# A change to a kernel

A Trainium2 kernel in raw Bass. Each change is traced through the code before it is run; then its result is given, and at the end why.

## The inputs

From the reference program:

~~~python
D_MODEL = 1024
BATCH = 1
SEQ = 512
DEPTH = 2
DEC_BATCH = 8
DEC_SEQ = 4
PAST_LEN = 2048
PAGE_SIZE = 128
D_MIX = D_MODEL
H_A = 4
DK_A = 128
DV_A = 128
CONV_W = 4
DELTA_CHUNK = 64
H_B = 4
HD_B = 64
DILATED = ((128, 1), (512, 4), (2048, 16))
MAX_WINDOW = 2048
WIN_STEPS = 128
BLK = 128
H_C = 4
DC = 32
DV_C = 2 * DC
NUM_BUCKETS = 32
REL_MAX_DIST = 2048
H_BIAS = H_B + H_C
D_FF = 2816
EPS = 1e-6
A_QK = H_A * DK_A
A_V = H_A * DV_A
A_CONV_CH = 2 * A_QK + A_V
A_Z = A_V
B_W = H_B * HD_B
C_QK = H_C * 2 * DC
C_V = H_C * DV_C
PROJ_SPLITS = (A_CONV_CH, A_CONV_CH + A_Z, A_CONV_CH + A_Z + H_A, A_CONV_CH + A_Z + 2 * H_A,
               A_CONV_CH + A_Z + 2 * H_A + 3 * B_W)
D_IN = PROJ_SPLITS[-1] + 2 * C_QK + C_V
kernel_name = 'hybrid_delta_dilated_diff_decoder_step'
~~~

The reference program's inputs, by name, type and shape:

~~~text
x_prompt: float32 [1, 512, 1024]
x_sample: float32 [8, 4, 1024]
state_delta: float32 [2, 8, 4, 128, 128]
state_conv: float32 [2, 8, 3, 1536]
cache_win_k: float32 [2, 8, 2048, 4, 64]
cache_win_v: float32 [2, 8, 2048, 4, 64]
cache_k: float32 [2, 160, 128, 4, 64]
cache_v: float32 [2, 160, 128, 4, 64]
page_table: int32 [8, 16]
w_in: float32 [2, 1024, 3592]
conv_w: float32 [2, 4, 1536]
a_log: float32 [2, 4]
dt_bias: float32 [2, 4]
a_norm_w: float32 [2, 128]
lambda_q1: float32 [2, 32]
lambda_k1: float32 [2, 32]
lambda_q2: float32 [2, 32]
lambda_k2: float32 [2, 32]
c_norm_w: float32 [2, 64]
rel_bias: float32 [32, 8]
w_out: float32 [2, 1024, 1024]
norm_ffn1: float32 [2, 1024]
w1_gate: float32 [2, 1024, 2816]
w1_up: float32 [2, 1024, 2816]
w1_down: float32 [2, 2816, 1024]
norm_mix: float32 [2, 1024]
norm_ffn2: float32 [2, 1024]
w2_gate: float32 [2, 1024, 2816]
w2_up: float32 [2, 1024, 2816]
w2_down: float32 [2, 2816, 1024]
final_norm: float32 [1024]
~~~

## The kernel

This version passes the check below. Parts that the changes do not touch are left out, as marked.

~~~python
from contextlib import ExitStack
import numpy as np
import concourse.bass as bass
from concourse import mybir
F32 = mybir.dt.float32
I32 = mybir.dt.int32
U32 = mybir.dt.uint32
ACT = mybir.ActivationFunctionType
ALU = mybir.AluOpType
AX = mybir.AxisListType.X
ds = bass.ds
D, DEPTH, FF, EPS = 1024, 2, 2816, 1e-6
SEQ, NB_S, T_S = 512, 8, 4
NS = NB_S * T_S
NT = SEQ + NS
HALF = NT // 2
KD = D // 128
NF = FF // 128
NH, DK, CONV_CH, CONV_W = 4, 128, 1536, 4
D_IN = 3592
BA_COL, BC_COL = 2048, 2056
NZ = 28
PAST, PAGE, PAGES, POOL_PAGES = 2048, 128, 16, 160
U_TAB = 2304
U_MAX = PAST + T_S - 1
NEG = -1.0e30
RING = 4
# ... lines 28 to 30 left out
    at, where = 0, {}
# ... lines 32 to 37 left out
def constant_arrays():
# ... lines 39 to 62 left out
    b4, hh, mm, tt = p // 32, p // 8 % 4, p // 4 % 2, p % 4
# ... lines 64 to 88 left out
    e[32] = np.where(count > 0, np.log(np.maximum(count, 1)), NEG)
    e[33] = np.where(dist >= 0, 0.0, NEG)
    pick = np.zeros((2, 8), np.float32)
    pick[0, :4] = 1.0
# ... lines 93 to 113 stand in the diff
    with ExitStack() as ctx:
        def sb(name, *shape, dt=F32):
            return ctx.enter_context(nc.sbuf_tensor(name, [128, *shape], dt))
        xT = sb("residual", KD, NT)
        hT = sb("normed_or_mixed", KD, NT)
        work = sb("hidden_or_projected", NZ * NT)
        wslot = sb("weight_slots", 2, 2048)
        strips = sb("prompt_bias", 8, SEQ)
# ... lines 122 to 125 left out
        vtok = sb("values_by_token", 5, 512)
# ... lines 127 to 129 left out
        lay_conv = sb("layer_conv", 48)
# ... lines 131 to 139 left out
        ps = ctx.enter_context(nc.psum_tensor("banks", [128, 8, 512], F32))
        flat = ps[:, :, :].rearrange("p b n -> p (b n)")
        def C(name, rows=128):
            lo, hi = where[name]
            return con[0:rows, lo:hi]
        def carve(tensor, start, *shape):
            n = int(np.prod(shape))
            v = tensor[:, start:start + n]
            if len(shape) == 2:
                v = v.rearrange("p (a b) -> p a b", a=shape[0])
            if len(shape) == 3:
                v = v.rearrange("p (a b c) -> p a b c", a=shape[0], b=shape[1])
            return v, start + n
# ... lines 153 to 167 left out
        y_rows, _ = carve(work, 0, 5, D)
# ... lines 169 to 178 left out
        at = 0
        k_rows, at = carve(arena, at, 5, 512)
        conv_tail, at = carve(arena, at, 12, 27)
        conv_out, at = carve(arena, at, CONV_CH)
        conv_in, at = carve(arena, at, CONV_CH)
        xs, at = carve(arena, at, 12, 8, 7)
        cvt, at = carve(arena, at, 2, NT)
        sq, at = carve(arena, at, 2, NT)
        rn, at = carve(arena, at, 2, NT)
        assert at <= 9900
        at = 0
# ... lines 190 to 193 left out
        gc, at = carve(arena, at, 4)
        kde, at = carve(arena, at, 4)
        ecol, at = carve(arena, at, 4)
        bege, at = carve(arena, at, 4)
        assert at <= 9900
        at = 0
        t = {}
        t["st"] = arena[:, 0:4096].rearrange("p (h b v) -> p h b v", h=4, b=8)
        at = 4096
# ... lines 203 to 208 left out
        sgc, at = carve(arena, at, 4)
        skde, at = carve(arena, at, 4)
        secol, at = carve(arena, at, 4)
        sbege, at = carve(arena, at, 4)
        assert at <= 9900
        vblk = carve(work, 0, 8, 128)[0], carve(work, 1024, 8, 128)[0]
        dead = 16 * NT
        c_rows, at = carve(work, 0, RING, 4, 256)
        c_kt, at = carve(work, at, 2, 2, 512)
        c_s, at = carve(work, at, PAST + NS)
        assert at <= dead
        b_rows, at = carve(work, 0, 2, 8, 256)
# ... lines 221 to 226 stand in the diff
        c_mx, start = carve(arena, at, 4)
        c_pt, at = carve(arena, start, 17, 64)
        qc_all, qend = arena[:, at:at + 1152], at + 1152
        b_pt, at = carve(arena, start, 9, 128)
        qb_all, at = arena[:, at:at + 2176], at + 2176
        at = max(qend, at)
        cv_rows, v_end = carve(arena, at, RING, 4, 256)
        bv_rows, v_end2 = carve(arena, at, 2, 8, 256)
        assert max(v_end, v_end2) <= 9900
# ... lines 236 to 248 left out
        p_pt, at = carve(arena, at, 2, 4, 128)
        p_mx, at = carve(arena, at, 2, 8)
# ... lines 251 to 255 left out
        def alone(eng):
            eng.sem_inc(s["passed"], 1)
        def window_block(blk):
            return (128 * blk, 128) if blk < 4 else (512 + 96 * (blk - 4), 96)
        def half(bank, h):
            return ps[:, bank + h, 0:HALF]
        def both(bank):
            return ps[:, bank:bank + 2, 0:HALF]
# ... lines 264 to 270 left out
        def _(sp):
            def ld(dst, src, name, inc=16):
                return sp.dma_start(dst, src).then_inc(s[name], inc)
# ... lines 274 to 294 left out
            for pg in range(4):
                src = bass.AP(tensor=A["page_table"].tensor, offset=pg, ap=[[0, 32], [4, 32]])
# ... lines 297 to 300 left out
            for h in range(8):
                src = bass.AP(tensor=scratch.tensor, offset=h * U_TAB + U_MAX - 384 - 127, ap=[[1, 128], [1, SEQ]])
# ... lines 303 to 310 left out
                   bass.AP(tensor=scratch.tensor, offset=off, ap=[[0, 8], [U_TAB, 4], [1, PAST + T_S]]), "in_rows")
            def load_gate(l, w, f, slot):
                for i, name in enumerate((f"w{w + 1}_gate", f"w{w + 1}_up")):
                    dst = wslot[:, slot, 1024 * i:1024 * i + 1024].rearrange("p (k n) -> p k n", k=KD)
                    src = A[name][ds(l, 1), :, ds(f * 128, 128)].rearrange("l (k p) n -> p (l k) n", p=128)
                    ld(dst, src, f"w_loaded{slot}")
            def load_down(l, w, o, slot):
                dst = wslot[:, slot, 0:11 * 128].rearrange("p (k n) -> p k n", k=11)
                src = A[f"w{w + 1}_down"][ds(l, 1), slot * 1408:slot * 1408 + 1408, ds(o * 128, 128)]
                ld(dst, src.rearrange("l (k p) n -> p (l k) n", p=128), f"w_loaded{slot}", 32)
            def load_wide(l, name, col, slot):
                dst = wslot[:, slot, :].rearrange("p (k n) -> p k n", k=KD)
                src = A[name][ds(l, 1), :, ds(col, 256)].rearrange("l (k p) n -> p (l k) n", p=128)
                ld(dst, src, f"w_loaded{slot}", 32)
            def ffn_loads(l, w):
# ... lines 326 to 332 left out
                with sp.Fori(1, 11) as j:
                    for slot in range(2):
                        sp.wait_ge(s["gu_done"], it * 22 + j * 2 + slot - 1)
                        load_gate(l, w, j * 2 + slot, slot)
                for slot in range(2):
                    sp.wait_ge(s["gu_done"], it * 22 + 21 + slot)
                    load_down(l, w, 0, slot)
                with sp.Fori(1, 8) as o:
                    for slot in range(2):
# ... lines 342 to 353 stand in the diff
                        load_wide(l, "w_in", j * 512 + slot * 256, slot)
                with sp.Fori(4, 7) as j:
                    for slot in range(2):
                        sp.wait_ge(s["proj_done"], l * 28 + 4 * j + 2 * slot - 2)
                        load_wide(l, "w_in", j * 512 + slot * 256 + 8, slot)
                for slot in range(2):
                    sp.wait_ge(s["proj_done"], l * 28 + 26 + 2 * slot)
                    load_wide(l, "w_out", slot * 256, slot)
                sp.wait_ge(s["state_done"], l * 5 + 5)
                for h in range(NH):
                    ld(t["st"][:, h], A["state_delta"][ds(l, 1), :, h].rearrange("l b k v -> k (l b) v"), "st_in")
                def load_window(name, dst, n, slot, sem):
                    rows = A[name][ds(l, 1), ds(n, 1)].rearrange("l b p h d -> (l b p) (h d)")
# ... lines 367 to 385 left out
        def _(gp):
            def st(dst, src, name):
                return gp.dma_start(dst, src).then_inc(s[name], 16)
            with gp.Fori(0, DEPTH) as l:
# ... lines 390 to 403 left out
                def load_chunk(name, n):
                    tag, dst = ("ck", c_rows) if name == "cache_k" else ("cv", cv_rows)
                    gp.wait_ge(s[tag + "_free"], l * 32 + n + 1)
                    alone(gp)
                    rows = A[name].rearrange("l n (k r) h d -> (l n k) (r h d)", r=4)
# ... lines 409 to 438 left out
        def _(pe):
# ... lines 440 to 446 left out
            def turn(out, in_, rows=128):
                return pe.transpose(out, in_, ident[0:rows, 0:rows])
# ... lines 449 to 511 left out
            def project(l):
# ... lines 513 to 533 left out
                for b in range(5):
                    n = 128 if b < 4 else NS
                    a = 2 + 2 * (b % 2)
                    if b >= 2:
                        pe.wait_ge(s["rows_a"], l * 5 + b - 1)
                        pe.wait_ge(s["rows_v"], l * 5 + b - 1)
                    for i, tile in enumerate((18, 19, 20, 21, 24, 25, 26, 27)):
                        mm = turn(ps[0:n, a + i // 4, 128 * (i % 4):128 * (i % 4) + 128], z[:, tile, 128 * b:128 * b + n])
                    mm.then_inc(s["rows_mm"], 1)
                pe.wait_ge(s["conv_tail"], l + 1)
                pe.wait_ge(s["rows_v"], l * 5 + 4)
# ... lines 545 to 555 stand in the diff
                for h in range(2):
                    mm = pe.matmul(half(2 * (u % 2), h), ones, sqb[:, u % 2, h * HALF:(h + 1) * HALF],
                                   start=True, stop=True)
                mm.then_inc(s["gmm"], 1)
            def chunk(l, c):
                it = l * 4 + c
                pe.wait_ge(s["staged"], it + 1)
                for h in range(NH):
                    turn(ps[:, 0, 128 * h:128 * h + 128], m["kc"][:, h, :])
# ... lines 565 to 687 left out
            def group_c(l, g):
                G = l * 2 + g
# ... lines 690 to 714 left out
                mm.then_inc(s["csn"], 1)
                pe.wait_ge(s["comb"], G + 1)
                for blk in range(16):
                    pe.matmul(ps[:, blk // 8, 64 * (blk % 8):64 * (blk % 8) + 64], c_s[:, 128 * blk:128 * blk + 128],
                              comb[:, :], start=True, stop=True)
                pe.matmul(ps[0:NS, 2, 0:64], c_s[:, PAST:PAST + NS], comb[:, :], start=True, stop=True).then_inc(s["cpt_mm"], 1)
                pe.wait_ge(s["cpt_sb"], G + 1)
# ... lines 722 to 737 stand in the diff
                    pe.wait_ge(s["bkt_a"], l * 8 + b + 1)
                    pe.wait_ge(s["bkt_v"], l * 8 + b + 1)
                    for pair in range(2):
                        for i, n in ((0, 512), (1, 384)):
                            mm = pe.matmul(ps[:, i, 0:n], qb_of(b, pair), b_kt[:, b % 2, pair, 512 * i:512 * i + n],
                                           start=b == 0 and pair == 0, stop=b == 7 and pair == 1)
                    mm.then_inc(s["bs_mm"], 1)
                for b in range(NB_S):
# ... lines 746 to 758 left out
                for b in range(NB_S):
                    for pair in range(2):
                        mm = pe.matmul(ps[:, 2, 0:NS], qb_of(b, pair), z[:, 18 + pair, SEQ:NT],
                                       start=b == 0 and pair == 0, stop=b == 7 and pair == 1)
                mm.then_inc(s["bsn"], 1)
                pe.wait_ge(s["bp"], l + 1)
                for blk in range(8):
                    lo, n = window_block(blk)
                    turn(flat[0:n, 128 * blk:128 * blk + 128], b_s[:, lo:lo + n])
                turn(ps[0:NS, 2, 0:128], b_s[:, KEYS_B:KEYS_B + NS]).then_inc(s["bpt_mm"], 1)
# ... lines 769 to 783 stand in the diff
                        pe.wait_ge(s["p_max"], l * 32 + u - 1)
                    for mp in range(maps(u)):
                        tq, tk, lo, n = qk_of(u, mp)
# ... lines 787 to 789 left out
                    mm.then_inc(s["p_mm"], 1)
                def turned(u):
                    pe.wait_ge(s["p_soft"], l * 32 + u + 1)
# ... lines 793 to 814 left out
            def w_out(l):
                pe.wait_ge(s["gdone"], l * 14 + 16)
                for o in range(8):
                    slot = o // 2 % 2
                    pe.wait_ge(s[f"w_loaded{slot}"], (l * 47 + 26 + o // 4 + 1) * 32)
                    if o >= 4:
                        pe.wait_ge(s["x_out"], l * 8 + o - 3)
# ... lines 822 to 825 left out
                                           hT[:, k, h * HALF:(h + 1) * HALF], start=k == 0, stop=k == KD - 1)
                    mm.then_inc(s["out_done"], 1)
            with pe.Fori(0, DEPTH) as l:
# ... lines 829 to 836 stand in the diff
                            square_sums(l * 14 + base + j * 2, u, C("ones"), sq)
                with pe.Fori(0, 4) as c:
                    chunk(l, c)
                sample_chunk(l)
                with pe.Fori(0, 2) as j:
                    for u in range(2):
                        square_sums(l * 14 + 8 + j * 2, u, C("ones"), sq2)
                with pe.Fori(0, 2) as g:
# ... lines 845 to 863 left out
        def _(act):
# ... lines 865 to 867 left out
            def copy(out, in_, scale=1.0):
                return act.activation(out, in_, ACT.Copy, scale=scale)
# ... lines 870 to 874 left out
            def norm(n):
                act.wait_ge(s["x_new"], n + 1)
                for k in range(KD):
                    act.activation(hT[:, k, :], xT[:, k, :], ACT.Square).then_inc(s["sq_done"], 1)
                act.wait_ge(s["ssq_done"], n + 1)
                act.activation(tok(gated[:, 0, :]), both(0), ACT.Sqrt, bias=eps, scale=1.0 / D).then_inc(s["rms"], 1)
            def ffn(l, w):
                it = l * 2 + w
                with act.Fori(0, 11) as j:
                    for slot in range(2):
# ... lines 885 to 896 stand in the diff
                act.drain()
                act.activation(spa[:, :, :], spa[:, :, :], ACT.Ln, bias=one).then_inc(s["soft"], 1)
                for b in range(5):
                    n = 128 if b < 4 else NS
                    act.wait_ge(s["rows_mm"], l * 5 + b + 1)
                    a = 3 + 2 * (b % 2)
                    copy(k_rows[0:n, b, 256:512], ps[0:n, a, 0:256])
# ... lines 904 to 914 stand in the diff
                    act.activation(sqb[:, u, :], src(u), ACT.Square).then_inc(s["gsq"], 1)
                for u in range(2):
# ... lines 917 to 924 stand in the diff
                it = l * 4 + c
                act.wait_ge(s["state_done"], l * 5 + c + 1)
                for i, name in enumerate(("qc", "kc", "vc")):
                    last = copy(m[name][:, :, :], z[:, 4 * i:4 * i + 4, ds(c * 128, 128)])
                last.then_inc(s["staged"], 1)
                act.wait_ge(s["dt_arg"], it + 1)
# ... lines 931 to 936 left out
                for h in range(NH):
# ... lines 938 to 940 left out
                    last = copy(m["VB"][:, h, :], ps[:, 1, hs], m["bB"][:, h, 0:1])
# ... lines 942 to 950 left out
            def sample_chunk(l):
                act.wait_ge(s["state_done"], l * 5 + 5)
                for i, name in enumerate(("qc", "kc", "vc")):
                    last = copy(t[name][:, :, :], z[:, 4 * i:4 * i + 4, SEQ:NT])
# ... lines 955 to 961 left out
                for h in range(NH):
# ... lines 963 to 965 left out
                    last = copy(t["VB"][0:NS, h, :], ps[0:NS, 1, hs], t["bB"][0:NS, h, 0:1])
# ... lines 967 to 970 left out
                copy(t["WQ"][:, :, :, 0:4], ps[:, 7, 0:128].rearrange("p (h b t) -> p h b t", h=4, b=8)).then_inc(s["x_act"], 1)
            def group_c(l, g):
                G = l * 2 + g
                for n in range(16):
                    act.wait_ge(s["ck_free"], G * 16 + n + 5)
                    act.wait_ge(s["cs_mm"], G * 16 + n + 1)
                    copy(c_kt[:, n % 2, 0, :], ps[:, 4 + 2 * (n % 2), :]).then_inc(s["kt_a"], 1)
                act.wait_ge(s["c_max"], G + 1)
                act.activation(c_s[:, :], c_s[:, :], ACT.Exp, bias=c_mx[:, 1:2], accum_out=c_mx[:, 2:3]).then_inc(s["c_exp"], 1)
# ... lines 980 to 985 stand in the diff
                    act.wait_ge(s["bs_mm"], l * 8 + b + 1)
                    copy(b_kt[:, b % 2, 0, :], flat[:, 2048:2048 + KEYS_B]).then_inc(s["bkt_a"], 1)
                act.wait_ge(s["b_max"], l + 1)
                act.activation(b_s[:, :], b_s[:, :], ACT.Exp, bias=c_mx[:, 1:2], accum_out=c_mx[:, 2:3]).then_inc(s["b_exp"], 1)
                act.wait_ge(s["bpt_mm"], l + 1)
# ... lines 991 to 996 stand in the diff
                        wid = 128 * (u % 4 + 1)
                        act.wait_ge(s["p_max"], l * 32 + u + 1)
                        for mp in range(maps(u)):
                            row = p_s[:, u % 2, mp, 0:wid]
                            last = act.activation(row, row, ACT.Exp, bias=p_mx[:, u % 2, 2 + mp:3 + mp],
                                                  accum_out=p_mx[:, u % 2, 4 + mp:5 + mp])
                        last.then_inc(s["p_exp"], 1)
# ... lines 1004 to 1042 left out
        def _(dve):
# ... lines 1044 to 1046 left out
            stt = dve.scalar_tensor_tensor
# ... lines 1048 to 1054 left out
            for i in range(2):
                for l in range(DEPTH):
                    last = dve.reduce_sum(small[:, 16 + 2 * i + l:17 + 2 * i + l], lam_prod[:, i, 32 * l:32 * l + 32], AX)
# ... lines 1058 to 1106 left out
            def ffn(l, w):
                it = l * 2 + w
                with dve.Fori(0, 11) as j:
                    for slot in range(2):
                        dve.wait_ge(s["silu"], it * 22 + j * 2 + slot + 1)
                        dst = hidden[:, ds(j * 2 + slot, 1), :].rearrange("p a (h n) -> p (a h) n", h=2)
                        dve.tensor_tensor(dst, tok(gated[:, slot, :]), both(4 * slot + 2), ALU.mult).then_inc(s["gu_free"], 1)
                with dve.Fori(0, 4) as j:
                    for u in range(2):
                        dve.wait_ge(s["down_done"], it * 8 + j * 2 + u + 2)
# ... lines 1117 to 1128 stand in the diff
                dve.drain()
# ... lines 1130 to 1140 stand in the diff
                    a = 2 + 2 * (b % 2)
                    cp(k_rows[0:n, b, 0:256], ps[0:n, a, 0:256])
                    cp(vtok[0:n, b, 0:256], ps[0:n, a, 256:512]).then_inc(s["rows_a"], 1)
                dve.wait_ge(s["soft"], l + 1)
# ... lines 1145 to 1178 stand in the diff
                return ps[:, bank, 0:256].rearrange("p (h n) -> p h n", h=2)
            def chunk(l, c):
                it = l * 4 + c
                cp(m["gB"][:, :, :], over(gdec[:, ds(c, 1), :].rearrange("p a h -> p (a h)"), 128))
                cp(m["bB"][:, :, :], over(beta[:, ds(c, 1), :].rearrange("p a h -> p (a h)"), 128)).then_inc(s["gb"], 1)
                dve.wait_ge(s["decay_mm"], it + 1)
# ... lines 1185 to 1188 left out
                dve.tensor_tensor(kde[:, :], four(2)[:, :, 127], gc[:, :], ALU.subtract).then_inc(s["dt_arg"], 1)
# ... lines 1190 to 1224 left out
                for h in range(NH):
                    last = stt(m["S"][:, h, :], m["S"][:, h, :], m["eG"][:, h, 127:128], ps[:, 4, 128 * h:128 * h + 128],
                               ALU.mult, ALU.add)
                last.then_inc(s["state_done"], 1)
            def sample_chunk(l):
# ... lines 1230 to 1239 left out
                dve.tensor_tensor(skde[q, :], ps[q, 4, 4:8], sgc[q, :], ALU.subtract).then_inc(s["x_dt"], 1)
# ... lines 1241 to 1264 left out
                for h in range(NH):
                    last = t["eG"][:, h, :].rearrange("p (b t) -> p b t", b=8)[:, :, 3]
# ... lines 1267 to 1287 left out
            def group_c(l, g):
                G = l * 2 + g
                scale = 32 ** -0.5
                for pair in range(2):
                    for quad in range(4):
                        h2, mp = quad // 2, quad % 2
                        rows = slice(32 * quad, 32 * quad + 32)
                        off = 128 * pair + (2 * pair + h2) * 8 + mp * 4
                        dst = qc_all.rearrange("p (b x) -> p b x", b=4)[rows, :, off:off + 4]
                        src = z[rows, 22 + pair, ds(g * 16 + SEQ, 16)].rearrange("p (b t) -> p b t", b=4)
                        last = cp(dst, src)
# ... lines 1299 to 1303 left out
                dve.wait_ge(s["csn"], G + 1)
                stt(c_s[:, 0:PAST], flat[:, 0:PAST], scale, bias_c[:, 0:PAST], ALU.mult, ALU.add)
                stt(c_s[:, PAST:PAST + NS], ps[:, 4, 0:NS], scale, bias_cn[:, ds(g, 1), :].rearrange("p a n -> p (a n)"),
                    ALU.mult, ALU.add)
                dve.drain()
                dve.reduce_max(c_mx[:, 0:1], c_s[:, :], AX)
                dve.drain()
                dve.tensor_scalar(c_mx[:, 1:2], c_mx[:, 0:1], -1.0, None, ALU.mult).then_inc(s["c_max"], 1)
                dve.wait_ge(s["c_exp"], G + 1)
# ... lines 1313 to 1324 stand in the diff
                scale = 64 ** -0.5
                dve.memset(qb_all, 0.0)
                dve.drain()
                for pair in range(2):
                    for h2 in range(2):
                        rows = slice(64 * h2, 64 * h2 + 64)
                        off = 128 * pair + (2 * pair + h2) * 4
                        dst = qb_all.rearrange("p (b x) -> p b x", b=8)[rows, :, off:off + 4]
                        last = cp(dst, z[rows, 16 + pair, SEQ:NT].rearrange("p (b t) -> p b t", b=8))
                last.then_inc(s["bq"], 1)
                for b in range(NB_S):
                    dve.wait_ge(s["bk_free"], l * 8 + b + 3)
                    dve.wait_ge(s["bs_mm"], l * 8 + b + 1)
                    cp(b_kt[:, b % 2, 1, :], flat[:, 3072:3072 + KEYS_B]).then_inc(s["bkt_v"], 1)
                dve.wait_ge(s["bsn"], l + 1)
                stt(b_s[:, 0:KEYS_B], flat[:, 0:KEYS_B], scale, bias_b[:, :], ALU.mult, ALU.add)
                stt(b_s[:, KEYS_B:KEYS_B + NS], ps[:, 2, 0:NS], scale, bias_bn[:, :], ALU.mult, ALU.add)
                dve.drain()
                dve.reduce_max(c_mx[:, 0:1], b_s[:, :], AX)
                dve.drain()
                dve.tensor_scalar(c_mx[:, 1:2], c_mx[:, 0:1], -1.0, None, ALU.mult).then_inc(s["b_max"], 1)
                dve.wait_ge(s["b_exp"], l + 1)
# ... lines 1347 to 1358 stand in the diff
                def logits(u):
                    par, wid, n = u % 2, 128 * (u % 4 + 1), maps(u)
                    dve.wait_ge(s["p_mm"], l * 32 + u + 1)
                    if u >= 2:
                        dve.wait_ge(s["ppt_mm"], l * 32 + u - 1)
                    scale = (64 if u < 16 else 32) ** -0.5
                    for mp in range(n):
                        stt(p_s[:, par, mp, 0:wid], ps[:, 2 * par + mp, 0:wid], scale, strips[:, u // 4, SEQ - wid:SEQ],
# ... lines 1367 to 1370 left out
                    dve.tensor_scalar(p_mx[:, par, 2:2 + n], p_mx[:, par, 0:n], -1.0, None, ALU.mult).then_inc(s["p_max"], 1)
                def weights(u):
# ... lines 1373 to 1377 left out
                    last = dve.tensor_scalar(p0, p0, p_mx[:, par, 6:7], None, ALU.mult)
                    if n == 2:
                        dve.tensor_scalar(p_mx[:, par, 5:6], p_mx[:, par, 7:8], lam, -1.0, ALU.mult, ALU.mult)
                        dve.drain()
                        last = stt(p0, p1, p_mx[:, par, 5:6], p0, ALU.mult, ALU.add)
                    last.then_inc(s["p_soft"], 1)
                def result(u):
                    head = u // 4
                    rows = slice(64 * (head % 2), 64 * (head % 2) + 64)
# ... lines 1387 to 1396 left out
            with dve.Fori(0, DEPTH) as l:
# ... lines 1398 to 1400 left out
                cp(lay_rows[:, :], key_rows[:, ds(l, 1), :].rearrange("p l n -> p (l n)"))
                cp(ea, a_log_c[:, ds(l * 4, 4)])
                cp(dtb, dt_c[:, ds(l * 4, 4)])
                cp(lay_ba[:, :, :], all_ba[:, ds(l, 1)].rearrange("p l k n -> p (l k) n"))
                dve.drain()
                dve.tensor_scalar(sign, C("m1"), lam, -1.0, ALU.mult, ALU.mult)
                dve.tensor_tensor(cnorm, lay_norm[:, 25:26], C("oml")[:, ds(l, 1)], ALU.mult)
                dve.drain()
# ... lines 1409 to 1414 stand in the diff
                    for u in range(2):
                        inverse_root(l * 14 + j * 2, u, rn)
                        q = tile_of(z, j * 2 + u)
                        stt(q, q, DK ** -0.5, rn[:, u, :], ALU.mult, ALU.mult).then_inc(s["gdone"], 1)
                with dve.Fori(0, 2) as j:
                    for u in range(2):
                        inverse_root(l * 14 + 4 + j * 2, u, rn)
                        k = tile_of(z, j * 2 + u + 4)
                        dve.tensor_tensor(k, k, rn[:, u, :], ALU.mult).then_inc(s["gdone"], 1)
# ... lines 1424 to 1436 left out
                        dve.tensor_tensor(o, o, tile_of(z, j * 2 + u + 12), ALU.mult).then_inc(s["gdone"], 1)
# ... lines 1438 to 1449 left out
                    dve.tensor_tensor(tok(xT[:, o, :]), tok(xT[:, o, :]), both(2 * (o % 4)), ALU.add).then_inc(s["x_out"], 1)
# ... lines 1451 to 1468 left out
def kernel(**inputs):
# ... lines 1470 to 1474 left out
    given.update(consts=consts, buckets=buckets, pick=pick)
# ... lines 1476 to 1481 left out
    scratch = nc.dram_tensor("bias_tables", (8, U_TAB), F32, kind="Internal").ap()
# ... lines 1483 to 1485 left out
~~~

## The check

Each version is built for the chip and then run in the instruction-level simulator with its race detector on. The run must end, and the outputs must be finite and agree with the reference within bounds. A version can fail by a data race, a semaphore race, a deadlock, NaN or inf, wrong values, a read of memory that it has not written, or a refusal by the build. The simulator fills memory that was never written with NaN and refuses most reads of bytes that still belong to an earlier tile.

## Change 1, to the kernel above

~~~diff
--- before.py
+++ after.py
@@ -93,21 +93,21 @@
     pick[1, 4:] = 1.0
     return c, e, pick
 SIGNALS = (
-    "b_exp", "b_max", "b_out", "ba_mm", "ba_sb", "bege", "bk_free", "bk_in0", "bk_in1", "bkt_a", "bkt_v",
-    "bp", "bpt_mm", "bpt_sb", "bq", "bs_mm", "bsn", "bv_free", "bv_in0", "bv_in1", "c_exp", "c_group_done",
-    "c_max", "ck_free", "ck_in0", "ck_in1", "ck_in2", "ck_in3", "comb", "conv_acc", "conv_done", "conv_in",
-    "conv_in_mm", "conv_rows", "conv_rows_mm", "conv_tail", "cpt_mm", "cpt_sb", "cq", "cs_mm", "csn",
-    "cv_free", "cv_in0", "cv_in1", "cv_in2", "cv_in3", "decay_mm", "delta_out", "down_done", "down_free",
-    "down_half", "dt_arg", "exp_done", "gb", "gdone", "gmm", "gsq", "gsqrt", "gu_done", "gu_free", "h_done",
-    "in_bias", "in_const", "in_lam", "in_pages", "in_rows", "in_strip", "in_vec", "in_x", "kkqk", "kt_a",
-    "kt_v", "kv_done", "lam_exp", "lam_sums", "layer_vecs", "m_mm", "m_sb", "mu_mm", "nw_sb", "o_mm",
-    "out_done", "p_exp", "p_max", "p_mm", "p_out", "p_soft", "passed", "po_mm", "ppt_mm", "ppt_sb", "proj_a",
-    "proj_done", "proj_v", "rms", "rows_a", "rows_mm", "rows_out", "rows_v", "s_mm", "setup_ev", "setup_mm",
-    "silu", "soft", "sq_done", "ssq_done", "st_in", "st_new", "st_out", "staged", "state_done", "t_mm",
-    "t_up", "table_out", "tm_mm", "tokm", "u_up", "vn_mm", "vn_sb", "w_loaded0", "w_loaded1", "w_mm",
-    "x_act", "x_bege", "x_decay", "x_dt", "x_gb", "x_kkqk", "x_lt", "x_m", "x_mu", "x_new", "x_nw", "x_o",
-    "x_out", "x_qe", "x_s", "x_so", "x_t", "x_u", "x_vb", "x_vn", "x_vnsb", "x_w", "x_ws", "y_mm", "y_out",
-    "y_rows",
+    "b_exp", "b_max", "b_out", "b_pv", "b_pv_mm", "ba_mm", "ba_sb", "bege", "bk_free", "bk_in0", "bk_in1",
+    "bkt_a", "bkt_v", "bp", "bpt_mm", "bpt_sb", "bq", "bs_mm", "bsn", "bv_free", "bv_in0", "bv_in1", "c_exp",
+    "c_group_done", "c_max", "c_pv", "c_pv_mm", "ck_free", "ck_in0", "ck_in1", "ck_in2", "ck_in3", "comb",
+    "conv_acc", "conv_done", "conv_in", "conv_in_mm", "conv_rows", "conv_rows_mm", "conv_tail", "cpt_mm",
+    "cpt_sb", "cq", "cs_mm", "csn", "cv_free", "cv_in0", "cv_in1", "cv_in2", "cv_in3", "decay_mm",
+    "delta_out", "down_done", "down_free", "down_half", "dt_arg", "exp_done", "gb", "gdone", "gmm", "gsq",
+    "gsqrt", "gu_done", "gu_free", "h_done", "in_bias", "in_const", "in_lam", "in_pages", "in_rows",
+    "in_strip", "in_vec", "in_x", "kkqk", "kt_a", "kt_v", "kv_done", "lam_exp", "lam_sums", "layer_vecs",
+    "m_mm", "m_sb", "mu_mm", "nw_sb", "o_mm", "out_done", "p_exp", "p_max", "p_mm", "p_out", "p_soft",
+    "passed", "po_mm", "ppt_mm", "ppt_sb", "proj_a", "proj_done", "proj_v", "rms", "rows_a", "rows_mm",
+    "rows_out", "rows_v", "s_mm", "setup_ev", "setup_mm", "silu", "soft", "sq_done", "ssq_done", "st_in",
+    "st_new", "st_out", "staged", "state_done", "t_mm", "t_up", "table_out", "tm_mm", "tokm", "u_up",
+    "vn_mm", "vn_sb", "w_loaded0", "w_loaded1", "w_mm", "x_act", "x_bege", "x_decay", "x_dt", "x_gb",
+    "x_kkqk", "x_lt", "x_m", "x_mu", "x_new", "x_nw", "x_o", "x_out", "x_qe", "x_s", "x_so", "x_t", "x_u",
+    "x_vb", "x_vn", "x_vnsb", "x_w", "x_ws", "y_mm", "y_out", "y_rows",
 )
 def trunk(nc, A, O, scratch):
     where, n_const = columns()
@@ -221,6 +221,8 @@
         b_kt, at = carve(work, at, 2, 2, KEYS_B)
         b_s, at = carve(work, at, KEYS_B + NS)
         assert at <= dead
+        pv_rows, at = carve(work, RING * 1024, 8, 256)
+        assert RING * 1024 == 2 * 8 * 256
         sq2, at = carve(arena, 0, 2, NT)
         rn2, at = carve(arena, at, 2, NT)
         comb, at = carve(arena, at, 64)
@@ -342,12 +344,12 @@
                         sp.wait_ge(s["down_half" if slot == 0 else "down_done"], it * 8 + o + 1)
                         load_down(l, w, o, slot)
             with sp.Fori(0, DEPTH) as l:
+                sp.wait_ge(s["x_new"], l * 3 + 1)
+                ld(conv_in[0:24, :], A["state_conv"][ds(l, 1)].rearrange("l b j c -> (l b j) c"), "conv_in")
                 ffn_loads(l, 0)
                 for slot in range(2):
                     sp.wait_ge(s["down_half" if slot == 0 else "down_done"], l * 16 + 8 + 1)
                     load_wide(l, "w_in", slot * 256, slot)
-                sp.wait_ge(s["x_new"], l * 3 + 2)
-                ld(conv_in[0:24, :], A["state_conv"][ds(l, 1)].rearrange("l b j c -> (l b j) c"), "conv_in")
                 with sp.Fori(1, 4) as j:
                     for slot in range(2):
                         sp.wait_ge(s["proj_done"], l * 28 + 4 * j + 2 * slot - 2)
@@ -545,11 +547,6 @@
                 for c in range(12):
                     mm = turn(ps[0:27, 5 + c // 4, 128 * (c % 4):128 * (c % 4) + 128], conv_tail[:, c, :])
                 mm.then_inc(s["conv_rows_mm"], 1)
-                pe.wait_ge(s["conv_in"], (l + 1) * 16)
-                alone(pe)
-                for c in range(12):
-                    mm = turn(ps[:, 1, 24 * c:24 * c + 24], conv_in[0:24, 128 * c:128 * c + 128], 24)
-                mm.then_inc(s["conv_in_mm"], 1)
             def square_sums(base, u, ones, sqb):
                 pe.wait_ge(s["gsq"], base + u + 1)
                 pe.wait_ge(s["gsqrt"], base + u + 1)
@@ -722,16 +719,21 @@
                 for n in range(16):
                     b, kc = n // 4, n % 4
                     pe.wait_ge(s[f"cv_in{n % RING}"], (G * 4 + n // RING + 1) * 16)
+                    out = ps[0:16, 4 + b // 2, 256 * (b % 2):256 * (b % 2) + 256]
                     if kc == 0:
-                        for pair in range(2):
-                            pe.matmul(ps[:, 4 + pair, 8 * b:8 * b + 8], vtok[0:NS, 4, 256 + 128 * pair:384 + 128 * pair],
-                                      c_pt[0:NS, 16, 16 * b + 8 * pair:16 * b + 8 * pair + 8], start=True, stop=False)
+                        alone(pe)
+                        pe.matmul(out, c_pt[0:NS, 16, 16 * b:16 * b + 16], vtok[0:NS, 4, 256:512], start=True, stop=False)
                     for pg in range(4):
-                        for pair in range(2):
-                            mm = pe.matmul(ps[:, 4 + pair, 8 * b:8 * b + 8], cv_rows[:, n % RING, pg, 128 * pair:128 * pair + 128],
-                                           c_pt[:, 4 * kc + pg, 16 * b + 8 * pair:16 * b + 8 * pair + 8],
-                                           start=False, stop=kc == 3 and pg == 3)
+                        mm = pe.matmul(out, c_pt[:, 4 * kc + pg, 16 * b:16 * b + 16], cv_rows[:, n % RING, pg, :],
+                                       start=False, stop=kc == 3 and pg == 3)
                     mm.then_inc(s["cv_free"], 1)
+                pe.wait_ge(s["c_pv"], G + 1)
+                alone(pe)
+                for b in range(4):
+                    for pair in range(2):
+                        mm = turn(ps[:, 6, 32 * b + 16 * pair:32 * b + 16 * pair + 16],
+                                  pv_rows[0:16, b, 128 * pair:128 * pair + 128], 16)
+                mm.then_inc(s["c_pv_mm"], 1)
             def sample_b(l):
                 pe.wait_ge(s["bq"], l + 1)
                 def scores(b):
@@ -769,15 +771,21 @@
                 pe.wait_ge(s["bpt_sb"], l + 1)
                 for b in range(NB_S):
                     pe.wait_ge(s[f"bv_in{b % 2}"], (l * 4 + b // 2 + 1) * 32)
+                    out = ps[0:16, 4 + b // 2, 256 * (b % 2):256 * (b % 2) + 256]
+                    alone(pe)
+                    pe.matmul(out, b_pt[0:NS, 8, 16 * b:16 * b + 16], vtok[0:NS, 4, 0:256], start=True, stop=False)
+                    for blk in range(8):
+                        n = window_block(blk)[1]
+                        mm = pe.matmul(out, b_pt[0:n, blk, 16 * b:16 * b + 16], bv_rows[0:n, b % 2, blk, :],
+                                       start=False, stop=blk == 7)
+                    mm.then_inc(s["bv_free"], 1)
+                pe.wait_ge(s["b_pv"], l + 1)
+                alone(pe)
+                for b in range(NB_S):
                     for pair in range(2):
-                        pe.matmul(ps[:, 4 + pair, 8 * b:8 * b + 8], vtok[0:NS, 4, 128 * pair:128 * pair + 128],
-                                  b_pt[0:NS, 8, 16 * b + 8 * pair:16 * b + 8 * pair + 8], start=True, stop=False)
-                        for blk in range(8):
-                            n = window_block(blk)[1]
-                            mm = pe.matmul(ps[:, 4 + pair, 8 * b:8 * b + 8], bv_rows[0:n, b % 2, blk, 128 * pair:128 * pair + 128],
-                                           b_pt[0:n, blk, 16 * b + 8 * pair:16 * b + 8 * pair + 8],
-                                           start=False, stop=blk == 7)
-                    mm.then_inc(s["bv_free"], 1)
+                        mm = turn(ps[:, 0, 32 * b + 16 * pair:32 * b + 16 * pair + 16],
+                                  pv_rows[0:16, b, 128 * pair:128 * pair + 128], 16)
+                mm.then_inc(s["b_pv_mm"], 1)
             def prompt(l):
                 def scores(u):
                     if u >= 2:
@@ -829,8 +837,16 @@
                 pe.wait_ge(s["layer_vecs"], l + 1)
                 norm(l * 3)
                 ffn(l, 0)
+                pe.wait_ge(s["conv_in"], (l + 1) * 16)
+                alone(pe)
+                for c in range(12):
+                    mm = turn(ps[:, 6, 24 * c:24 * c + 24], conv_in[0:24, 128 * c:128 * c + 128], 24)
+                mm.then_inc(s["conv_in_mm"], 1)
                 norm(l * 3 + 1)
                 project(l)
+                pe.wait_ge(s["rows_a"], l * 5 + 5)
+                pe.wait_ge(s["rows_v"], l * 5 + 5)
+                alone(pe)
                 for base in (0, 4):
                     with pe.Fori(0, 2) as j:
                         for u in range(2):
@@ -885,12 +901,24 @@
                         act.wait_ge(s["gu_done"], it * 22 + j * 2 + slot + 1)
                         act.wait_ge(s["gu_free"], it * 22 + j * 2 + slot + 1)
                         act.activation(tok(gated[:, slot, :]), both(4 * slot), ACT.Silu).then_inc(s["silu"], 1)
+            def tile_of(v, i):
+                return v[:, ds(i, 1), :].rearrange("p a n -> p (a n)")
             def project(l):
-                with act.Fori(0, 7) as j:
+                def evacuate(j, slot):
+                    act.wait_ge(s["proj_done"], l * 28 + j * 4 + slot * 2 + 1)
+                    dst = z[:, ds(j * 4 + slot * 2, 1), :].rearrange("p a (h n) -> p (a h) n", h=2)
+                    copy(dst, both(4 * slot)).then_inc(s["proj_a"], 1)
+                with act.Fori(0, 3) as j:
                     for slot in range(2):
-                        act.wait_ge(s["proj_done"], l * 28 + j * 4 + slot * 2 + 1)
-                        dst = z[:, ds(j * 4 + slot * 2, 1), :].rearrange("p a (h n) -> p (a h) n", h=2)
-                        copy(dst, both(4 * slot)).then_inc(s["proj_a"], 1)
+                        evacuate(j, slot)
+                        for u in range(2):
+                            act.wait_ge(s["conv_acc"], l * 12 + j * 4 + slot * 2 + u + 1)
+                            alone(act)
+                            act.activation(tile_of(z, j * 4 + slot * 2 + u), cvt[:, u, :], ACT.Silu)\
+                                .then_inc(s["conv_done"], 1)
+                with act.Fori(3, 7) as j:
+                    for slot in range(2):
+                        evacuate(j, slot)
                 act.wait_ge(s["ba_sb"], l + 1)
                 act.activation(beta[:, :, :], ba[:, :, 0:4], ACT.Sigmoid)
                 act.activation(spa[:, :, :], spa[:, :, :], ACT.Exp)
@@ -904,11 +932,6 @@
                     copy(vtok[0:n, b, 256:512], ps[0:n, a, 256:512]).then_inc(s["rows_v"], 1)
                 act.wait_ge(s["conv_rows_mm"], l + 1)
                 copy(conv_out[0:27, :], flat[0:27, 2560:2560 + CONV_CH]).then_inc(s["conv_rows"], 1)
-                with act.Fori(0, 6) as j:
-                    for u in range(2):
-                        act.wait_ge(s["conv_acc"], l * 12 + j * 2 + u + 1)
-                        dst = z[:, ds(j * 2 + u, 1), :].rearrange("p a n -> p (a n)")
-                        act.activation(dst, cvt[:, u, :], ACT.Silu).then_inc(s["conv_done"], 1)
             def squares(base, src, sqb, rnb, scale):
                 for u in range(2):
                     act.wait_ge(s["gmm"], base + u + 1)
@@ -917,8 +940,6 @@
                     act.wait_ge(s["gmm"], base + u + 3)
                     act.wait_ge(s["gdone"], base + u + 1)
                     act.activation(tok(rnb[:, u, :]), both(2 * u), ACT.Sqrt, bias=eps, scale=scale).then_inc(s["gsqrt"], 1)
-            def tile_of(v, i):
-                return v[:, ds(i, 1), :].rearrange("p a n -> p (a n)")
             def two(bank):
                 return ps[:, bank, 0:256].rearrange("p (h n) -> p h n", h=2)
             def chunk(l, c):
@@ -980,6 +1001,8 @@
                 act.wait_ge(s["cpt_mm"], G + 1)
                 copy(c_pt[:, 0:16, :], flat[:, 0:1024].rearrange("p (k n) -> p k n", k=16))
                 copy(c_pt[0:NS, 16, :], ps[0:NS, 2, 0:64]).then_inc(s["cpt_sb"], 1)
+                act.wait_ge(s["cv_free"], G * 16 + 20)
+                copy(pv_rows[0:16, 0:4, :], flat[0:16, 2048:3072].rearrange("p (b n) -> p b n", b=4)).then_inc(s["c_pv"], 1)
             def sample_b(l):
                 for b in range(NB_S):
                     act.wait_ge(s["bk_free"], l * 8 + b + 3)
@@ -991,6 +1014,8 @@
                 copy(b_pt[:, 0:4, :], flat[:, 0:512].rearrange("p (k n) -> p k n", k=4))
                 copy(b_pt[0:96, 4:8, :], flat[0:96, 512:1024].rearrange("p (k n) -> p k n", k=4))
                 copy(b_pt[0:NS, 8, :], ps[0:NS, 2, 0:128]).then_inc(s["bpt_sb"], 1)
+                act.wait_ge(s["bv_free"], l * 8 + 10)
+                copy(pv_rows[0:16, :, :], flat[0:16, 2048:4096].rearrange("p (b n) -> p b n", b=8)).then_inc(s["b_pv"], 1)
             def prompt(l):
                 for u in range(33):
                     if u < 32:
@@ -1117,12 +1142,45 @@
                         x = xT[:, ds(j * 2 + u, 1), :].rearrange("p a (h n) -> p (a h) n", h=2)
                         stt(x, both(4 * u), 0.5, x, ALU.mult, ALU.add).then_inc(s["down_free"], 1)
                 dve.drain().then_inc(s["x_new"], 1)
+            def tile_of(v, i):
+                return v[:, ds(i, 1), :].rearrange("p a n -> p (a n)")
             def project(l):
-                with dve.Fori(0, 7) as j:
+                def evacuate(j, slot):
+                    dve.wait_ge(s["proj_done"], l * 28 + j * 4 + slot * 2 + 2)
+                    dst = z[:, ds(j * 4 + slot * 2 + 1, 1), :].rearrange("p a (h n) -> p (a h) n", h=2)
+                    cp(dst, both(4 * slot + 2)).then_inc(s["proj_v"], 1)
+                def convolve(c, u):
+                    zc, acc = tile_of(z, c), cvt[:, u, :]
+                    zs = zc[:, SEQ:NT].rearrange("p (b t) -> p b t", b=8)
+                    acc_s = acc[:, SEQ:NT].rearrange("p (b t) -> p b t", b=8)
+                    xc = xs[:, ds(c, 1), :, :].rearrange("p a b t -> p (a b) t")
+                    tail = conv_tail[:, ds(c, 1), :].rearrange("p a n -> p (a n)")
+                    cp(tail[:, 0:3], zc[:, SEQ - 3:SEQ])
+                    cp(tail[:, 3:27].rearrange("p (b j) -> p b j", b=8), zs[:, :, 1:4])
+                    cp(xc[:, :, 3:7], zs)
+                    dve.wait_ge(s["conv_done"], l * 12 + c + 1)
+                    for tap in (3, 2, 1, 0):
+                        cw = lay_conv[:, ds(c + 12 * tap, 1)]
+                        d = 3 - tap
+                        if tap == 3:
+                            dve.tensor_scalar(acc[:, 0:SEQ], zc[:, 0:SEQ], cw, None, ALU.mult)
+                            dve.drain()
+                            last = dve.tensor_scalar(acc_s, xc[:, :, 3:7], cw, None, ALU.mult)
+                        else:
+                            dve.drain()
+                            stt(acc[:, d:SEQ], zc[:, 0:SEQ - d], cw, acc[:, d:SEQ], ALU.mult, ALU.add)
+                            last = stt(acc_s, xc[:, :, tap:tap + 4], cw, acc_s, ALU.mult, ALU.add)
+                    last.then_inc(s["conv_acc"], 1)
+                with dve.Fori(0, 3) as j:
                     for slot in range(2):
-                        dve.wait_ge(s["proj_done"], l * 28 + j * 4 + slot * 2 + 2)
-                        dst = z[:, ds(j * 4 + slot * 2 + 1, 1), :].rearrange("p a (h n) -> p (a h) n", h=2)
-                        cp(dst, both(4 * slot + 2)).then_inc(s["proj_v"], 1)
+                        evacuate(j, slot)
+                        dve.wait_ge(s["proj_a"], l * 14 + j * 2 + slot + 3)
+                        convolve(j * 4 + slot * 2, 0)
+                        convolve(j * 4 + slot * 2 + 1, 1)
+                with dve.Fori(3, 7) as j:
+                    for slot in range(2):
+                        evacuate(j, slot)
+                dve.drain().then_inc(s["conv_tail"], 1)
                 dve.wait_ge(s["ba_mm"], l + 1)
                 cp(ba[:, 0:4, :], ps[:, 0, 0:32].rearrange("p (b n) -> p b n", b=4))
                 cp(ba[0:NS, 4, :], ps[0:NS, 0, 32:40])
@@ -1130,11 +1188,6 @@
                 dve.tensor_tensor(spb[:, :, :], ba[:, :, 4:8], per_head(dtb, 5), ALU.add)
                 dve.drain()
                 stt(spa[:, :, :], spb[:, :, :], -1.0, spb[:, :, :], ALU.mult, ALU.min).then_inc(s["ba_sb"], 1)
-                dve.wait_ge(s["proj_a"], l * 14 + 16)
-                cp(conv_tail[:, :, 0:3], z[:, 0:12, SEQ - 3:SEQ])
-                cp(conv_tail[:, :, 3:27].rearrange("p c (b j) -> p c b j", b=8),
-                   z[:, 0:12, SEQ:NT].rearrange("p c (b t) -> p c b t", b=8)[:, :, :, 1:4]).then_inc(s["conv_tail"], 1)
-                cp(xs[:, :, :, 3:7], z[:, 0:12, SEQ:NT].rearrange("p c (b t) -> p c b t", b=8))
                 for b in range(5):
                     n = 128 if b < 4 else NS
                     dve.wait_ge(s["rows_mm"], l * 5 + b + 1)
@@ -1145,34 +1198,10 @@
                 stt(spb[:, :, :], spb[:, :, :], 0.0, spa[:, :, :], ALU.max, ALU.add)
                 dve.drain()
                 stt(gdec[:, :, :], spb[:, :, :], -1.0, per_head(ea, 5), ALU.mult, ALU.mult)
-                dve.wait_ge(s["conv_in_mm"], l + 1)
-                cp(xs[:, :, :, 0:3], ps[:, 1, 0:288].rearrange("p (c b j) -> p c b j", c=12, b=8))
-                dve.drain()
-                with dve.Fori(0, 6) as j:
-                    for u in range(2):
-                        c = j * 2 + u
-                        acc = cvt[:, u, :]
-                        acc_s = acc[:, SEQ:NT].rearrange("p (b t) -> p b t", b=8)
-                        zc = z[:, ds(c, 1), :].rearrange("p a n -> p (a n)")
-                        xc = xs[:, ds(c, 1), :, :].rearrange("p a b t -> p (a b) t")
-                        dve.wait_ge(s["conv_done"], l * 12 + j * 2 + u + 1)
-                        for tap in (3, 2, 1, 0):
-                            cw = lay_conv[:, ds(c + 12 * tap, 1)]
-                            d = 3 - tap
-                            if tap == 3:
-                                dve.tensor_scalar(acc[:, 0:SEQ], zc[:, 0:SEQ], cw, None, ALU.mult)
-                                last = dve.tensor_scalar(acc_s, xc[:, :, 3:7], cw, None, ALU.mult)
-                            else:
-                                dve.drain()
-                                stt(acc[:, d:SEQ], zc[:, 0:SEQ - d], cw, acc[:, d:SEQ], ALU.mult, ALU.add)
-                                last = stt(acc_s, xc[:, :, tap:tap + 4], cw, acc_s, ALU.mult, ALU.add)
-                        last.then_inc(s["conv_acc"], 1)
             def inverse_root(base, u, rnb):
                 dve.wait_ge(s["gsqrt"], base + u + 3)
                 dve.reciprocal(rnb[:, u, :], rnb[:, u, :])
                 dve.drain()
-            def tile_of(v, i):
-                return v[:, ds(i, 1), :].rearrange("p a n -> p (a n)")
             def four(bank, n=128):
                 return ps[:, bank, 0:4 * n].rearrange("p (h n) -> p h n", h=4)
             def two(bank):
@@ -1313,12 +1342,13 @@
                 dve.reciprocal(c_mx[:, 3:4], c_mx[:, 2:3])
                 dve.drain()
                 dve.tensor_scalar(comb[:, :], C("comb"), c_mx[:, 3:4], sign, ALU.mult, ALU.mult).then_inc(s["comb"], 1)
-                dve.wait_ge(s["cv_free"], G * 16 + 20)
+                dve.wait_ge(s["c_pv_mm"], G + 1)
                 for pair in range(2):
                     for h2 in range(2):
                         rows = slice(64 * h2, 64 * h2 + 64)
                         dst = hT[rows, 6 + pair, ds(g * 16 + SEQ, 16)].rearrange("p (b t) -> p b t", b=4)
-                        src = ps[rows, 4 + pair, 0:32].rearrange("p (b x) -> p b x", b=4)[:, :, 4 * h2:4 * h2 + 4]
+                        at = 16 * pair + 4 * (2 * pair + h2)
+                        src = ps[rows, 6, 0:128].rearrange("p (b x) -> p b x", b=4)[:, :, at:at + 4]
                         last = cp(dst, src)
                 last.then_inc(s["c_group_done"], 1)
             def sample_b(l):
@@ -1347,12 +1377,13 @@
                 dve.reciprocal(c_mx[:, 3:4], c_mx[:, 2:3])
                 dve.drain()
                 dve.tensor_scalar(b_s[:, :], b_s[:, :], c_mx[:, 3:4], None, ALU.mult).then_inc(s["bp"], 1)
-                dve.wait_ge(s["bv_free"], l * 8 + 10)
+                dve.wait_ge(s["b_pv_mm"], l + 1)
                 for pair in range(2):
                     for h2 in range(2):
                         rows = slice(64 * h2, 64 * h2 + 64)
                         dst = hT[rows, 4 + pair, SEQ:NT].rearrange("p (b t) -> p b t", b=8)
-                        src = ps[rows, 4 + pair, 0:64].rearrange("p (b x) -> p b x", b=8)[:, :, 4 * h2:4 * h2 + 4]
+                        at = 16 * pair + 4 * (2 * pair + h2)
+                        src = ps[rows, 0, 0:256].rearrange("p (b x) -> p b x", b=8)[:, :, at:at + 4]
                         last = cp(dst, src)
                 last.then_inc(s["b_out"], 1)
             def prompt(l):
@@ -1409,6 +1440,8 @@
                 dve.tensor_tensor(sign, sign, C("m0"), ALU.add).then_inc(s["layer_vecs"], 1)
                 norm(l * 3, lay_norm[:, 0:8])
                 ffn(l, 0)
+                dve.wait_ge(s["conv_in_mm"], l + 1)
+                cp(xs[:, :, :, 0:3], ps[:, 6, 0:288].rearrange("p (c b j) -> p c b j", c=12, b=8))
                 norm(l * 3 + 1, lay_norm[:, 8:16])
                 project(l)
                 with dve.Fori(0, 2) as j:
~~~

### Trace

1. Hunks in order.
- SIGNALS: adds `b_pv`, `b_pv_mm`, `c_pv`, `c_pv_mm`.
- `trunk`: adds `pv_rows` in `work`, from 4096.
- SP: the `conv_in` load moves ahead of `ffn_loads(l, 0)`, on `x_new` l*3+1.
- PE `project`: the state transposes (bank 1) go.
- PE `group_c`: probabilities become stationary; output is 16 rows in banks 4-5; transposes go to bank 6.
- PE `sample_b`: the same in banks 4-7; transposes go to bank 0.
- PE layer loop: state transposes go to bank 6 after `ffn(l, 0)`; waits on `rows_a` and `rows_v` precede `square_sums`.
- ACT: evacuation and Silu are interleaved; two copies into `pv_rows` are added.
- DVE: convolution is interleaved with evacuation; `conv_tail` signals later; outputs are read from banks 6 and 0; the `xs[..., 0:3]` copy moves before the norm.

2. Space. `c_rows` is 4·4·256 = 4096, so `c_kt` is 4096..6144, exactly `pv_rows` (8·256 = 2048). `c_s` begins at 6144. For B, `b_rows` ends at 4096, `b_kt` (2·2·896) is 4096..7680, and `b_s` follows. Of these C and B buffers, `pv_rows` therefore aliases only transposed keys. The assert reads 4096 == 4096, and `at` is reassigned by `sq2`. The build has no complaint here.

3. Can the early `conv_in` load hang SP? Layer 0 needs `x_new` 1, which setup supplies. Layer 1 needs 4: three increments in layer 0 plus setup's. The loads for layer 0's second FFN precede SP's next trip, so no cycle forms. The bytes are arena 4420..5956 (2560+324+1536 = 4420). At `x_new` 4 layer 0's attention is over, and `st`, 0..4096, lies below. Whether setup or `gated` uses these bytes is in lines left out.

4. Bank 6 after the FFN. It was last read by DVE as `both(4 * slot + 2)`, slot 1, before `gu_free`. The down products consume all 22 hidden tiles, hence that last multiply. Down results use `both(4 * u)`, banks 0-1 and 4-5. PE then writes 12·24 = 288 columns, and DVE copies them after `conv_in_mm`. Projection later writes bank 6 for slot 1. It needs the normalized `hT`, which DVE produces after this copy on its strict FIFO. The wait lines themselves are left out, but the wait for that `hT` orders the pair.

5. Interleaved convolution, l=0. First trip j=0, slot 0: ACT copies z tile 0 and raises `proj_a`. The old full wait was l*14+16 for 14 copies, so the base is 2, and DVE's `l * 14 + j * 2 + slot + 3` = 3 means one copy. DVE wrote tile 1 itself, and the drains inside `convolve(0, 0)` precede its use. `conv_done` waits 1 and 2 are met by the two initial credits that the formula implies. Tile 2 waits 3, meaning Silu of tile 0 done, so `cvt[:, 0]` is free. Middle, j=1, slot 1: tiles 6 and 7, `proj_a` 6, `conv_done` 7 and 8. Last, j=2, slot 1: tiles 10 and 11, `conv_acc` 11 and 12. ACT trip k waits on DVE trip k; of ACT's work, DVE waits only on the copy in trip k and Silus of earlier trips. No cycle between the two.

6. Same-engine reads in `convolve`. The DVE page warns that read-after-write is unsafe without a separation. `cp(xc[:, :, 3:7], zs)` is followed by an `acc` multiply, then `dve.drain()`, before `xc` is read. Each later tap begins with a drain. Raw tails are copied before `conv_acc`, so Silu cannot overwrite tile c first. `dve.drain().then_inc(s["conv_tail"], 1)` closes the tail copies before PE's transposes.

7. Did moving the convolution remove protection for banks 0-3? Formerly `gsq` followed the convolution, which followed the row copies on DVE. The new `rows_a` and `rows_v` waits at l*5+5 demand all five blocks (base 0, since b=2 waits for 1). They cover banks 2-3 and, through DVE order, the `ba` reads of bank 0. Banks 5-7 are read by ACT before its squares.

8. Group C. `c_pt[0:NS, 16, 16 * b:16 * b + 16]` is [32, 16] and `vtok[0:NS, 4, 256:512]` is [32, 256]; the output is [16, 256], legal and within half a bank. Does `start=True` for b=1 clear bits of b=0 in bank 4? Yes, but b=0 ended at n=3, and the PSUM page of the Trainium skill says the flag clears bits, not data. b=2 and b=3 do likewise in bank 5. ACT waits `cv_free` G*16+20 (base 4), then copies 2048:3072, banks 4-5, into four 256-wide rows.

9. The copy overwrites `c_kt`; PE read it before PV, so `cv_free` orders that. Bank 6's old key transposes were evacuated before the scores that fed `comb`. For group 1, ACT's first `c_kt` write waits `ck_free` 21, raised by PE after the `pv_rows` transposes. DVE reaches its write after `c_pv_mm`. Bank 6 is next written by n=1 transposes; group 1's DVE query build and `cq` follow the DVE read. The PE line waiting on it lies in lines left out.

10. Indices. Transposed column is 32b+16·pair+x, with x = 8·pair+4·h2+t. The reader's `at = 16 * pair + 4 * (2 * pair + h2)` gives 0, 4, 24, 28; the last slice ends at 32. This agrees. The local `at` shadows nothing used later in these functions.

11. Group B. b=0..7 land in banks 4..7, two per bank, sequentially. `bv_free` l*8+10 is base 2 plus eight. ACT's 2048:4096 reshapes to 8·256. The `b_kt` beneath is dead by then. Bank 0 held turned probabilities, copied before `bpt_sb`, which PE awaited. The identity slice is [16, 16] for 16 input rows.

12. After `b_pv_mm`, DVE reads bank 0. Who writes it next? If `prompt` follows, `scores(0)` writes bank `2 * par + mp` = 0, and its `p_max` wait applies only from u=2. Formerly DVE read banks 4-5, so this overlap is new. DVE raises `b_out` after the read. No printed line awaits it; lines 787 to 789, 793 to 814 and 845 to 863, holding the loop and order, are left out. The signal was created for some waiter, and PE before the prompt stage is a natural place, but the printed text does not settle it.

13. Weighing. Counts, shapes, aliases and drains agree. The riskiest new access is the DVE read of bank 0 against prompt scores; only an unseen wait on `b_out` would close it, and if none stands there a PSUM race comes first. The conv read path is closed by its drains, and PV by `c_pv` and `b_pv`. No printed line shows a certain failure. The forecast is a pass, with a bank 0 race as the main alternative.

Verdict before the run: it passes the check (chance of passing: 62 in 100).

### Result

The version passed the check.

## Why change 1 passed

A near version failed with a data race:

~~~text
PsumBankConflict: PSUM bank conflict (core 0): PE WRITE(banks) and the earlier DVE READ(banks) both use PSUM bank 2, partitions 0-31, and nothing orders them: the earlier instruction is DVE instruction #258 and engine PE is only synchronized with DVE instructions through #254.
Prior Instruction I-5508 : DVE TensorCopy out=[dt.float32@values_by_token_set+2048:[[2560, 32], [1, 256]]] in=[dt.float32@banks_set+1280:[[4096, 32], [1, 256]]]  update:S[rows_a]++1
[cut]
~~~

From that version to this one:

~~~diff
--- before.py
+++ after.py
@@ -845,4 +845,7 @@
                 norm(l * 3 + 1)
                 project(l)
+                pe.wait_ge(s["rows_a"], l * 5 + 5)
+                pe.wait_ge(s["rows_v"], l * 5 + 5)
+                alone(pe)
                 for base in (0, 4):
                     with pe.Fori(0, 2) as j:
~~~

The riskiest place is the entry to `square_sums` after `project(l)`, where PE writes `half(2 * (u % 2), h)`: banks 0-1, then 2-3.

The last row block, b=4, has a=2. DVE copies `ps[0:n, a, 256:512]` into `vtok` and raises `rows_a`.

Inside `project`, PE's last `rows_a` wait is l*5+3 (b=4), which covers blocks 0 to 2 only. In the old kernel the convolution followed the row copies on DVE, and ACT's Silus, which come before its squares, waited for it on `conv_acc`, so `gsq` implied that those copies were over. Change 1 moves the convolution ahead of them, and `gsq` no longer says so.

The near version lacks the waits on `rows_a` and `rows_v` at l*5+5. Its message names a DVE read of bank 2, column 256 (offset 1280), 32 partitions, `update:S[rows_a]++1`: block 4. PE was synchronized only through #254. At two copies per block, #258 ends block 4 and #254 ends block 2, which matches l*5+3. The PE write is likely that of u=1.

The `rows_a` wait restores the order. The rule comes from the message and the Trainium skill's PSUM page: two engines on one bank and quadrant must be ordered.

On a chip. No chip run of this version is shown, and a pass in the simulator leaves that open.

The trace in hindsight. The forecast was right. Step 7 decided it: it saw that `gsq` used to follow the row copies through the convolution, and that the new waits at l*5+5 "demand all five blocks". The near version's race on bank 2 confirms this.



Step 12 left open the DVE read of bank 0 against `scores(0)`, with `b_out`'s waiter among left-out lines; the pass settles that the simulator met no conflict there. Steps 3, 4 and 9 also leaned on left-out lines (setup, the down waits, where PE raises `ck_free`); the pass settles them for the simulator too.

To carry over. When a stage moves ahead of another on one engine's queue, list what its completion signal used to imply about the stage it passed, and check that every later writer of those PSUM banks is still ordered after that stage.
